# A change to a kernel

A Trainium2 kernel in raw Bass. Each change is traced through the code before it is run; then its result is given, and at the end why.

## The inputs

From the reference program:

~~~python
D_MODEL = 1024
BATCH = 1
SEQ = 512
DEPTH = 2
DEC_BATCH = 8
DEC_SEQ = 1
PAST_LEN = 2048
PAGE_SIZE = 128
N_A_LAYERS = DEPTH // 2
N_B_LAYERS = DEPTH - N_A_LAYERS
D_FF = 2816
HG_HEADS = 8
HG_DK = D_MODEL // HG_HEADS
HG_DV = D_MODEL // HG_HEADS
HG_CHUNK = 64
MLA_HEADS = 8
QK_NOPE = 128
QK_ROPE = 64
V_HEAD = 128
KV_RANK = 256
Q_RANK = 384
ROPE_THETA = 10000.0
Q_BLOCK = 128
EPS = 1e-6
SM_SCALE = (QK_NOPE + QK_ROPE) ** -0.5
kernel_name = 'hgrn2_mla_yoco_macaron_step'
_drawn_inputs = setup_inputs
def setup_inputs(seed: int = 0) -> dict:
    key = jax.random.key(seed)
    ks = iter(jax.random.split(key, 40))
    D = D_MODEL
    n_pages = PAST_LEN // PAGE_SIZE
    n_pool = (DEC_BATCH * n_pages * 5) // 4
    def nrm(shape, scale):
        return scale * jax.random.normal(next(ks), shape, jnp.float32)
    def gain(shape):
        return 1.0 + nrm(shape, 0.02)
    page_table = jax.random.permutation(next(ks), n_pool)[: DEC_BATCH * n_pages]
    page_table = page_table.reshape(DEC_BATCH, n_pages).astype(jnp.int32)
    return {
        'x_prompt': nrm((BATCH, SEQ, D), 1.0),
        'x_sample': nrm((DEC_BATCH, DEC_SEQ, D), 1.0),
        'c_prompt': nrm((BATCH, D), 1.0),
        'c_sample': nrm((DEC_BATCH, D), 1.0),
        'state_hgrn': nrm((N_A_LAYERS, DEC_BATCH, HG_HEADS, HG_DK, HG_DV), 0.5),
        'cache_ckv': nrm((n_pool, PAGE_SIZE, KV_RANK), 1.0),
        'cache_krope': nrm((n_pool, PAGE_SIZE, QK_ROPE), 1.0),
        'page_table': page_table,
        'w_ada': nrm((DEPTH, D, 9 * D), 0.5 * D ** -0.5),
        'b_ada': nrm((DEPTH, 9 * D), 0.02),
        'g_norm': gain((DEPTH, 3, D)),
        'w_ffn_gu': nrm((DEPTH, 2, D, 2 * D_FF), D ** -0.5),
        'w_ffn_down': nrm((DEPTH, 2, D_FF, D), D_FF ** -0.5),
        'hg_w_in': nrm((N_A_LAYERS, D, 4 * D), D ** -0.5),
        'hg_lb': nrm((N_A_LAYERS + 1, D), 0.5),
        'hg_g_out': gain((N_A_LAYERS, D)),
        'hg_w_out': nrm((N_A_LAYERS, D, D), D ** -0.5),
        'kv_w_ada': nrm((D, 2 * D), 0.5 * D ** -0.5),
        'kv_b_ada': nrm((2 * D,), 0.02),
        'kv_g_norm': gain((D,)),
        'kv_w_down': nrm((D, KV_RANK + QK_ROPE), D ** -0.5),
        'kv_g_latent': gain((KV_RANK,)),
        'kv_w_uk': nrm((KV_RANK, MLA_HEADS, QK_NOPE), KV_RANK ** -0.5),
        'kv_w_uv': nrm((KV_RANK, MLA_HEADS, V_HEAD), KV_RANK ** -0.5),
        'q_w_down': nrm((N_B_LAYERS, D, Q_RANK), D ** -0.5),
        'q_g_norm': gain((N_B_LAYERS, Q_RANK)),
        'q_w_up': nrm((N_B_LAYERS, Q_RANK, MLA_HEADS, QK_NOPE + QK_ROPE), Q_RANK ** -0.5),
        'attn_w_out': nrm((N_B_LAYERS, MLA_HEADS * V_HEAD, D), (MLA_HEADS * V_HEAD) ** -0.5),
        'g_final': gain((D,)),
    }
def setup_inputs(seed=0):
    import zlib
    import numpy as np
    out = dict(_drawn_inputs(seed))
    spreads = {}
    factors = {'cache_ckv': 5.157,
     'cache_krope': 8.0,
     'g_norm': 3.114,
     'hg_g_out': 8.0,
     'kv_g_norm': 8.438,
     'kv_g_latent': 8.012,
     'q_g_norm': 8.0,
     'g_final': 2.732,
     'kv_b_ada': 2.759}
    for name, (base, spread) in spreads.items():
        noise = np.random.default_rng([zlib.crc32(name.encode()), seed]).standard_normal(out[name].shape)
        drawn = base * np.exp(spread * noise) if base else spread * noise
        out[name] = __import__('jax').numpy.asarray(drawn.astype(out[name].dtype))
    for name, factor in factors.items():
        out[name] = (out[name] * factor).astype(out[name].dtype)
    return out
~~~

## The kernel

This version passes the check below. Parts that the changes do not touch are left out, as marked.

~~~python
from contextlib import ExitStack, contextmanager
import concourse.bass as bass
from concourse import mybir
F32 = mybir.dt.float32
F32R = mybir.dt.float32r
U32 = mybir.dt.uint32
I32 = mybir.dt.int32
ALU = mybir.AluOpType
ACT = mybir.ActivationFunctionType
AX_X = mybir.AxisListType.X
P = 128
D = 1024
KD = D // P
NP = 512
NS = 8
NT = NP + NS
HT = NT // 2
NX = NT + 2
HIDDEN = (slice(0, HT), slice(HT, NT))
# ... lines 20 to 24 left out
H = 8
# ... lines 26 to 36 left out
RAW = 4
AHEAD = 2
SLOT = 2048
LAND = 64
ADA_K = 2
ADA_S = KD // ADA_K
# ... lines 43 to 45 left out
C_L0, C_KV, C_L1 = 0, 72, 88
NMOD = 160
V_NORM, V_FINAL, V_KVN, V_LAT, V_Q, V_HG, V_LB = 0, 48, 56, 64, 66, 69, 77
NVEC = 93
# ... lines 50 to 53 left out
ADA_FIRST = 2
LATE = 26
ADA_ROUNDS = {(0, 0): (3, 2), (0, 1): (3, 2), (1, 0): (3, 0), (1, 1): (0, 0)}
def _stream():
    def ffn(l, j):
        out = []
# ... lines 60 to 67 stand in the diff
class Tally:
    def __init__(self):
        self.n, self.per, self.i = {}, {}, None
    def add(self, key, by=1):
        self.n[key] = self.n.get(key, 0) + by
    def at(self, key, extra=0, times=1):
        v = self.n.get(key, 0) * times + extra
        if self.i is not None and self.per.get(key, 0):
            return self.i * (self.per[key] * times) + v
        return v
# ... lines 78 to 82 left out
    def loop(self, eng, count, per):
        before = dict(self.n)
# ... lines 85 to 88 left out
        for k in list(self.n):
            step = self.n[k] - before.get(k, 0)
# ... lines 91 to 115 stand in the diff
def build(nc, a, y_prompt, y_sample, st_prompt, st_sample, ckv_prompt, kr_prompt, ckv_sample, kr_sample):
    ctx = ExitStack()
    with ctx:
        at = [(nc.sbuf_base + 63) // 64 * 64]
# ... lines 120 to 136 left out
        def sem(name):
            return ctx.enter_context(nc.semaphore(name))
        x = place("x", [P, KD, NT])
        hn = at[0]
        hn_hi = place("hn_hi", [P, KD, NX], F32R)
        hn_lo = place("hn_lo", [P, KD, NX], F32R)
# ... lines 143 to 146 left out
        bias = place("bias", [P, NMOD])
        vec = place("vec", [P, NVEC])
# ... lines 149 to 156 left out
        ones = place("ones", [P, P])
        eps = place("eps", [P, 1])
# ... lines 159 to 168 left out
        idx = place("idx", [P, NS], I32)
# ... lines 170 to 183 left out
        sq = place("sq", [P, 2, NT])
        root = place("root", [P, NT])
        rstd = place("rstd", [P, NT])
        tn = place("tn", [P, 2, NT])
        ar = at[0] = scr + 16704
        end = nc.sbuf_usable_end
# ... lines 190 to 201 left out
        (og, gg, qs, fg, kk, vv), e3 = group(
            ar, ("og", [P, H, NT], F32), ("gg", [P, H, NT], F32), ("qs", [P, 2, NT], F32), ("fg", [P, 2, NT], F32),
            ("kk", [P, 2, NT], F32), ("vv", [P, 2, NT], F32))
        (sgs, s1), e19 = group(scr, ("sgs", [P, 2, NT], F32), ("s1", [P, NT], F32))
        sgx, s2 = sgs[:, 0, :], sgs[:, 1, :]
        (attn, vn, kn_n, tot), e4 = group(
# ... lines 208 to 214 stand in the diff
            after_hnb, ("z", [P, QK, NT], F32), ("zr", [P, NT], F32), ("nat", [P, 2, KV + ROPE], F32))
# ... lines 216 to 247 left out
        pair = [ps[:, 2 * b:2 * b + 2, 0:HT] for b in range(3)]
        def two(ap):
            return ap.rearrange("p (h n) -> p h n", h=2)
# ... lines 251 to 257 left out
        slot_used = sem("slot_multiplied")
# ... lines 259 to 268 left out
        chain = sem("vector_step")
# ... lines 270 to 273 left out
        sq_done = sem("squares_made")
        stats_done = sem("squares_summed")
        root_done = sem("root_taken")
        x_root_s = sem("sample_root_taken")
        amod_done = sem("modulation_ready")
# ... lines 279 to 285 stand in the diff
        up_read = sem("up_chunk_read")
        hid_done = sem("hidden_chunk_split")
        res_done = sem("residual_chunk_multiplied")
        x_upd = sem("x_chunk_updated")
# ... lines 290 to 294 left out
        i_read = sem("i_chunk_read")
        q_ready = sem("recurrent_query_ready")
        v_ready = sem("recurrent_value_ready")
        g_ready = sem("recurrent_gate_ready")
        g_read = sem("g_chunk_read")
        fk_done = sem("forget_and_key_made")
        att_done = [sem(f"att_bank_multiplied{j}") for j in range(2)]
        att_read = [sem(f"att_bank_read{j}") for j in range(2)]
# ... lines 303 to 361 left out
        ada_v = [a["w_ada"][l].rearrange("(k p) n -> p k n", p=P) for l in range(2)]
        kvada_v = a["kv_w_ada"].rearrange("(k p) n -> p k n", p=P)
# ... lines 364 to 367 left out
        hgo_v = a["hg_w_out"][0].rearrange("(k p) n -> p k n", p=P)
# ... lines 369 to 379 left out
        def _(sp):
# ... lines 381 to 389 left out
            def columns(view, col, width, k0=0, kn=KD):
                h = (kn + 1) // 2
                def loads(w):
                    d = w[:, 0:kn * width].rearrange("p (k n) -> p k n", k=kn)
                    return [(d[:, 0:h, :], view[:, k0:k0 + h, bass.ds(col, width)]),
                            (d[:, h:kn, :], view[:, k0 + h:k0 + kn, bass.ds(col, width)])]
                return slot(loads)
# ... lines 397 to 401 left out
            def ada(view, col, s):
                columns(view, col, D, ADA_K * s, ADA_K)
# ... lines 404 to 424 left out
            def hgrn_project(h, g0):
                def loads(w):
                    d = w.rearrange("p (k g n) -> p k g n", k=KD, g=2)
                    return [(d[:, :, g, :], hg_v[:, :, g0 + g, bass.ds(h * P, P)]) for g in range(2)]
                slot(loads)
# ... lines 430 to 432 left out
            ffn(0, 0, ada_v[0], ADA_FIRST * D)
            for g in range(2):
# ... lines 435 to 452 stand in the diff
                             kvd_v[:, :, KV:KV + ROPE]) for s in range(2)])
            ffn(1, 0, ada_v[1], 6 * D)
# ... lines 455 to 563 left out
        def _(pe):
            T = Tally()
            def split():
                T.add("lo")
                pe.wait_ge(split_done, T.at("lo"))
            def slabs(kn, width):
                b = T.n.get("slot", 0) % RAW
                return (w_hi[:, b, 0:kn * width].rearrange("p (k n) -> p k n", k=kn),
                        w_lo[b][:, 0:kn * width].rearrange("p (k n) -> p k n", k=kn))
# ... lines 573 to 579 left out
            def tile(m, halves, wh, wl, xh, xl, start, stop):
                for t in range(2):
                    mm = passes(m, t, halves[t], wh, wl, xh, xl, start, stop)
                return mm
            def chunk(m, halves, hi, lo, col, xh, xl, kn):
                for k in range(kn):
                    mm = tile(m, halves, hi[:, k, col:col + P], lo[:, k, col:col + P], xh[:, k, :], xl[:, k, :],
                              k == 0, k == kn - 1)
                return mm
# ... lines 589 to 607 left out
            def ada_comb():
                pe.wait_ge(rows_copied, T.at("ada"))
                if T.n.get("comb", 0) or T.i is not None:
                    pe.wait_ge(mods_added, T.at("comb"))
                for j in range(2):
                    mm = pe.transpose(ps[:, 7, j * P:(j + 1) * P], rows[:, j * P:(j + 1) * P], ident)
                mm.then_inc(comb_done, 1)
                T.add("comb")
# ... lines 616 to 632 left out
            def fresh_pair(hi, lo, xh, xl, stats, released=None):
# ... lines 634 to 654 left out
                ends = []
                for m in range(2):
                    c = slice(m * P, (m + 1) * P)
                    for k in range(KD):
# ... lines 659 to 672 stand in the diff
                pe.wait_ge(gate_read, T.at("up", 1))
                if first:
                    pe.wait_ge(x_upd, T.at("res", 1))
# ... lines 676 to 715 left out
            def ffn(l, j, xh, xl, hid, stats=True):
                due = False
                for half, mn in ((0, MFA), (1, MFB)):
# ... lines 719 to 737 left out
                    T.add("hid", mn)
# ... lines 739 to 760 stand in the diff
                    pe.wait_ge(att_read[b], T.at(f"att{b}", 1))
                    T.add("att")
                    T.add(f"att{b}")
                    return ps[:, 4 + b, :], att_done[b]
                for kind, j, n in events:
# ... lines 766 to 772 left out
                    elif kind == "tiles":
                        for idx in range(j, j + n):
                            c, k = divmod(idx, KD)
                            hi, lo = slabs(KD, 2 * P)
                            if k == 0:
# ... lines 778 to 787 left out
                                else:
                                    pe.wait_ge(f_read, T.at("proj", 1))
                            col = (c % 2) * P
                            mm = tile(c % 2, NORMED, hi[:, k, col:col + P], lo[:, k, col:col + P], hn_hi[:, k, :],
                                      hn_lo[:, k, :], k == 0, k == 7)
                            if k == 7:
                                mm.then_inc(slot_used if c % 2 else proj_mid, 1)
                                if c % 2:
# ... lines 796 to 807 stand in the diff
                        pe.wait_ge(fk_done, T.at("head", 1))
                        pe.wait_ge(q_ready, T.at("head", 1))
                        for c in range(4):
                            mm = pe.transpose(out[:, c * P:(c + 1) * P], vv[:, q, c * P:(c + 1) * P], ident)
                        mm.then_inc(done, 1)
# ... lines 813 to 840 left out
                    elif kind == "out":
# ... lines 842 to 849 left out
                        mm.then_inc(done, 1)
                    elif kind == "outs":
                        out, done = att()
                        pe.wait_ge(ss_done, T.at("head", 3, 2))
# ... lines 854 to 880 stand in the diff
            pe.transpose(ps[:, 5, 0:NVEC], vrow[:], ident[0:NVEC, 0:NVEC])
            pe.transpose(ps[:, 5, 128:128 + C_L1], brow0[:], ident[0:C_L1, 0:C_L1])
# ... lines 883 to 895 left out
            for _ in range(ADA_FIRST):
                for s in range(ADA_S):
                    ada(s)
# ... lines 899 to 912 stand in the diff
            pe.wait_ge(x_upd, T.at("res", 1))
            z_end, slot_end = fresh_pair(hi, lo, hn_hi, hn_lo, True, (x_upd, T.at("res", 2)))
            z_end.then_inc(z_done, 1)
            slot_end.then_inc(slot_used, 1)
# ... lines 917 to 1143 left out
                    mm = pe.matmul(o, wl, ol_hi[:, r, :, h], start=False, stop=(r == 1))
# ... lines 1145 to 1151 stand in the diff
                s, n = (slice(t * P, (t + 1) * P), P) if t < 4 else (slice(NP, NT), NS)
# ... lines 1153 to 1171 left out
        def _(act):
# ... lines 1173 to 1186 left out
            def ada(slab):
                split_hi()
                if slab == ADA_S - 1:
                    act.wait_ge(slot_used, T.at("slot", 1))
                    if T.n.get("ada", 0) or T.i is not None:
                        act.wait_ge(comb_done, T.at("ada"))
                    act.activation(rows[:], ps[:, 6, 0:ADA_W], ACT.Copy).then_inc(rows_copied, 1)
                    T.add("ada")
                T.add("slot")
# ... lines 1196 to 1206 left out
            def x_square(c, wait=None):
                if wait is not None:
                    act.wait_ge(*wait)
                if c >= 2:
                    act.wait_ge(xsq_added, T.at("xn", c - 1, KD - 1))
                act.activation(sq[:, c % 2, :], x[:, c, :], ACT.Square).then_inc(xsq_done, 1)
            def updated(c):
                return x_upd, T.at("res", 3 + c)
# ... lines 1215 to 1220 left out
            def scaled(c, xh):
                if c == 0:
                    act.wait_ge(amod_done, T.at("norm", 1))
                    T.add("norm")
                act.activation(xh[:, c, 0:NP], x[:, c, 0:NP], ACT.Copy, scale=amod[:, c, 0:1]).then_inc(aff_done, 1)
# ... lines 1226 to 1255 left out
            def out_projection(xh):
                for c in range(0, KD, 2):
                    split_hi()
                    T.add("slot")
                    for n in (c, c + 1):
# ... lines 1261 to 1266 stand in the diff
                    T.add("att")
                    T.add(f"att{b}")
                    return ps[:, 4 + b, :], att_done[b], T.at(f"att{b}"), att_read[b]
                for kind, j, n in events:
                    if kind in ("tiles", "fresh"):
                        if j in (0, LATE) or n == 16:
                            split_hi()
                        for c in range(4):
# ... lines 1275 to 1290 left out
                            else:
                                act.wait_ge(g_read, T.at("proj", 1))
                                act.wait_ge(q_ready, T.at("proj", 1))
                                hn = 0 if h is None else h + 1
                                act.activation(sgx.unsqueeze(1), gg[:, bass.ds(hn, 1), :], ACT.Sigmoid, bias=bcol[:, 4:5]
# ... lines 1296 to 1305 stand in the diff
                        act.activation(vn[:].rearrange("p c k -> p (c k)"), src, ACT.Copy).then_inc(read, 1)
                    elif kind == "kt":
                        src, done, count, read = att()
                        act.wait_ge(done, count)
                        act.activation(kn_n[:].rearrange("p c k -> p (c k)"), src, ACT.Copy).then_inc(read, 1)
                    elif kind == "outer":
                        src, done, count, read = att()
# ... lines 1313 to 1317 left out
                        mm.then_inc(read, 1)
                    elif kind == "out":
                        src, done, count, read = att()
                        act.wait_ge(done, count)
                        act.activation(og[:, bass.ds(h, 1), 0:NP], src.unsqueeze(1), ACT.Copy).then_inc(read, 1)
# ... lines 1323 to 1355 stand in the diff
            for _ in range(AHEAD):
                split_hi()
# ... lines 1358 to 1361 left out
            act.activation(vec[:], ps[:, 5, 0:NVEC], ACT.Copy).then_inc(start_c, 1)
# ... lines 1363 to 1371 left out
            for c in range(KD):
                x_square(c, (x_placed, KD + 1))
# ... lines 1374 to 1386 stand in the diff
                act.activation(dst, dst, ACT.Identity, bias=bcol[:, n % 3:n % 3 + 1]).then_inc(z_ready, 1)
            split_hi()
# ... lines 1389 to 1416 left out
            def att():
                b = T.n.get("att", 0) % 2
                T.add("att")
                T.add(f"att{b}")
                return ps[:, 4 + b, :], att_done[b], T.at(f"att{b}"), att_read[b]
# ... lines 1422 to 1509 left out
        def _(dve):
            T = Tally()
            def link(ins):
                ins.then_inc(chain, 1)
                T.add("chain")
                dve.wait_ge(chain, T.at("chain"))
# ... lines 1516 to 1540 left out
            def ada_slot():
                split_lo()
                T.add("slot")
            def split_act(src, hi, lo, done=None):
                link(dve.tensor_copy(hi, src))
                ins = dve.tensor_tensor(lo, src, hi, ALU.subtract)
                if done is not None:
                    ins.then_inc(done, 1)
# ... lines 1549 to 1556 left out
            def make_gate(base, factor):
                dve.wait_ge(mods_added, T.at("comb"))
                if T.n.get("res", 0):
                    dve.wait_ge(x_upd, T.at("res", 2, 2))
                link(dve.tensor_scalar(gate[:], mods[:, base:base + KD, :].rearrange("p c s -> p (c s)"), factor, None,
                                       ALU.mult))
# ... lines 1563 to 1572 left out
            def scaled(c, xh, xl):
                dve.wait_ge(aff_done, T.at("hn", c + 1))
                dve.scalar_tensor_tensor(xl[:, c, 0:NP], x[:, c, 0:NP], amod[:, c, 0:1], xh[:, c, 0:NP], ALU.mult,
                                         ALU.subtract).then_inc(hn_done, 1)
# ... lines 1577 to 1582 left out
            def norm(xh, xl):
                T.add("xn")
                dve.wait_ge(x_root_s, T.at("xn"))
                link(dve.reciprocal(rs8[:], root8[:]))
                samples(xh, xl)
                dve.wait_ge(x_root, T.at("xn"))
                dve.reciprocal(rstd[:, 0:NP], root[:, 0:NP])
                link(dve.memset(rstd[:, NP:NT], 1.0))
            def column(n, m):
                return dve.tensor_copy(bcol[:, n:n + 1], ps[:, 2 * m + 1, HT:HT + 1])
            def hidden(m, hid, col=None, fresh=None):
# ... lines 1594 to 1607 left out
                dve.tensor_tensor(two(hf[:]), pair[1], two(rstd[:]), ALU.mult).then_inc(up_read, 1)
                dve.wait_ge(up_read, T.at("up", 2))
                dve.wait_ge(silu_done, T.at("up", 1))
                link(dve.scalar_tensor_tensor(hf[:], hf[:], bcol[:, 2 + b:3 + b], sg[:, b, :], ALU.add, ALU.mult))
# ... lines 1612 to 1620 stand in the diff
                g0 = gate[:, bass.ds(c * SEQS, 1)]
                link(dve.tensor_tensor(t9[:, m, 0:NS], pair[m][:, 1, HT - NS:HT], gate[:, bass.ds(c * SEQS + 1, NS)],
# ... lines 1623 to 1628 left out
            def prepared(c, xh, xl):
                add_square(c)
                if xh is not None:
                    scaled(c, xh, xl)
# ... lines 1633 to 1647 left out
            def ffn(l, j, gate_base, hid, fresh=None, following=None, col=0):
                due = None
                for half, mn in ((0, MFA), (1, MFB)):
# ... lines 1651 to 1665 left out
                    else:
                        modulation(*following)
# ... lines 1668 to 1673 stand in the diff
                xh, xl = following[2:]
# ... lines 1675 to 1684 left out
            def hgrn_step(events, q, h, hnext, ada_col=None):
                def att():
                    b = T.n.get("att", 0) % 2
                    T.add("att")
                    T.add(f"att{b}")
                    return ps[:, 4 + b, :], att_done[b], T.at(f"att{b}"), att_read[b]
                for kind, j, n in events:
                    if kind in ("tiles", "fresh"):
# ... lines 1693 to 1721 left out
                    elif kind == "finish":
# ... lines 1723 to 1726 left out
                        elif j == 1:
# ... lines 1728 to 1730 left out
                            dve.tensor_scalar(kk[:, 1 - q, :], s2, ub, None, ALU.mult).then_inc(fk_done, 1)
                        else:
                            dve.wait_ge(act_part, T.at("proj", 2, 2))
                            g = gg[:, bass.ds(hnext, 1), :]
# ... lines 1735 to 1744 stand in the diff
                        src, done, count, read = att()
                        dve.wait_ge(done, count)
# ... lines 1747 to 1779 left out
                    elif kind == "outer":
# ... lines 1781 to 1783 left out
                        if j == 0:
                            dve.wait_ge(ss_in[q], T.at(f"head{q}", 16, 16))
                        for b in range(4):
                            t = 4 * j + b
                            ins = dve.scalar_tensor_tensor(ss[:, q, t, :], ss[:, q, t, :], fg[:, q, NP + t:NP + t + 1],
                                                           kvo[:, b, :], ALU.mult, ALU.add)
# ... lines 1790 to 1813 stand in the diff
                link(dve.reciprocal(tn[:, 1, :], root[:]))
# ... lines 1815 to 1818 left out
            dve.sem_inc(up_read, 1)
# ... lines 1820 to 1849 left out
            for c in range(KD):
                if c < KD - 1:
                    add_square(c)
# ... lines 1853 to 1866 stand in the diff
                    dve.wait_ge(z_done, 1 + 2 * (n // 3))
                else:
                    dve.wait_ge(slot_used, T.at("slot", 1))
# ... lines 1870 to 1908 left out
            def att():
                b = T.n.get("att", 0) % 2
                T.add("att")
                T.add(f"att{b}")
                return ps[:, 4 + b, :], att_done[b], T.at(f"att{b}"), att_read[b]
# ... lines 1914 to 2057 left out
_OUTS = [(1, NP, D), (NS, 1, D), (1, 1, H, P, P), (1, NS, H, P, P), (1, NP, KV), (1, NP, ROPE), (NS, 1, KV),
# ... lines 2059 to 2095 left out
    outs = [nc.dram_tensor(f"out_{i}", s, _mybir.dt.float32, kind="ExternalOutput").ap() for i, s in enumerate(_OUTS)]
# ... lines 2097 to 2099 left out
~~~

## The check

Each version is built for the chip and then run in the instruction-level simulator with its race detector on. The run must end, and the outputs must be finite and agree with the reference within bounds. A version can fail by a data race, a semaphore race, a deadlock, NaN or inf, wrong values, a read of memory that it has not written, or a refusal by the build. The simulator fills memory that was never written with NaN and refuses most reads of bytes that still belong to an earlier tile.

## Change 1, to the kernel above

~~~diff
--- before.py
+++ after.py
@@ -60,8 +60,8 @@
         for mn, rounds in zip((MFA, MFB), ADA_ROUNDS[l, j]):
             out += [SLOT, 0] * (ADA_S * rounds) + [SLOT] * (mn - ADA_S * rounds) + [mn // 2 * 256] * 8
         return out
-    hgrn = [SLOT, 0, 0, SLOT, 0, 0] + [SLOT, 0, SLOT, 0] * 7 + [0] * 2
-    return ([0] * (ADA_S * ADA_FIRST) + ffn(0, 0) + hgrn + [SLOT] * 4 + ffn(0, 1) + [SLOT, KD * P] + ffn(1, 0)
+    hgrn = [SLOT, 0, 0, SLOT, 0, 0] + [SLOT, 0, SLOT, 0] * 8
+    return ([0] * (ADA_S * ADA_FIRST) + ffn(0, 0) + hgrn + [SLOT] * 2 + ffn(0, 1) + [SLOT, KD * P] + ffn(1, 0)
             + [SLOT, KD * P] + [QK * 384, RK * 256, RK * 256] * 4 + [RK * D] + [SLOT] * 4 + ffn(1, 1))
 STREAM = _stream()
 SLOTS = len(STREAM)
@@ -91,25 +91,26 @@
             assert step == per.get(k, 0), (k, step, per.get(k, 0))
             self.n[k] = before.get(k, 0) + count * step
         self.per = {}
-def hgrn_events(project, slab=None):
-    t = (lambda a, n: [("tiles", a, n)]) if project else (lambda a, n: [])
-    ada = (lambda j: [("ada", slab + j, 0)]) if slab is not None else (lambda j: [])
-    comb = (lambda j: [("comb", j, 0)]) if slab == ADA_S - 2 else (lambda j: [])
+def hgrn_events(slab, normed=True):
+    t = lambda a, n: [("tiles", a, n)]
     g = lambda kind, j=0: [(kind, j, 0)]
-    fin = (lambda c: [("finish", c, 0)]) if project else (lambda c: [])
-    return (g("vt") + t(0, 3) + g("level", 0) + t(3, 3) + g("level", 1) + t(6, 3) + g("level", 2) + fin(0) + t(9, 3)
-            + g("level", 3) + t(12, 2) + g("outer", 0) + t(14, 2) + ada(0) + g("level", 4) + fin(1) + t(16, 2)
-            + g("level", 5) + t(18, 2) + g("outer", 1) + t(20, 2) + g("level", 6) + t(22, 2) + g("level", 7)
-            + t(24, 2) + g("kt") + t(26, 2) + g("state") + t(28, 2) + g("out") + t(30, 2) + ada(1)
-            + g("outs") + comb(0) + fin(3))
+    ada = lambda j: g("ada", slab + j)
+    norm = lambda kind: g(kind) if normed else []
+    comb = g("comb") if slab == ADA_S - 2 else []
+    return (g("vt") + t(0, 3) + g("level", 0) + t(3, 3) + g("level", 1) + t(6, 3) + g("level", 2) + g("finish", 0)
+            + t(9, 3) + g("level", 3) + t(12, 2) + g("outer", 0) + t(14, 2) + ada(0) + g("level", 4) + g("finish", 1)
+            + norm("square") + t(16, 2) + g("level", 5) + t(18, 2) + g("outer", 1) + t(20, 2) + g("level", 6) + t(22, 2)
+            + norm("stat") + g("level", 7) + t(24, 2) + g("outs", normed) + g("kt") + t(26, 2) + g("state") + norm("invert")
+            + t(28, 2) + g("out") + t(30, 2) + ada(1) + comb + g("finish", 3) + norm("apply") + g("end"))
 def last_events():
-    events, out, h = hgrn_events(False), [], 0
-    for e in events:
-        out.append(e)
-        if e[0] in ("level", "outer") and h < H - 1:
-            out.append(("norm", h, 0))
-            h += 1
-    return out + [("norm", n, 0) for n in range(h, H + 1)]
+    t = lambda a, n: [("first_out", a, n)]
+    g = lambda kind, j=0: [(kind, j, 0)]
+    return (g("vt") + t(0, 2) + g("level", 0) + t(2, 2) + g("level", 1) + t(4, 2) + g("level", 2) + t(6, 2)
+            + g("level", 3) + t(8, 2) + g("outer", 0) + t(10, 2) + g("level", 4) + g("square", 1) + t(12, 2) + g("level", 5)
+            + t(14, 2) + g("ada", 2) + g("outer", 1) + t(16, 2) + g("level", 6) + t(18, 2) + g("stat") + g("level", 7)
+            + g("outs", True) + t(20, 2) + g("kt") + t(22, 2) + g("state") + g("invert") + g("out") + g("apply")
+            + t(24, 2) + g("end") + g("square", 2) + t(26, 2) + g("stat") + g("stats") + g("invert") + g("apply", 2) + t(28, 4)
+            + g("ada", 3) + g("comb"))
 def project_events():
     return [("fresh", 0, 16), ("finish", 0, 0), ("ada", 0, 0), ("ada", 1, 0), ("finish", 1, 0), ("tiles", 16, 16),
             ("ada", 2, 0), ("ada", 3, 0), ("comb", 0, 0), ("finish", 3, 0)]
@@ -208,7 +209,6 @@
             scr + 8448, ("attn", [P, NP], F32), ("vn", [P, 4, P], F32), ("kn_n", [P, 4, P], F32),
             ("tot", [P, NP], F32))
         (o_hi, o_lo), _ = group(ar, ("o_hi", [P, H, NT], F32R), ("o_lo", [P, H, NT], F32R))
-        norm_root, norm_t = [kk[:, 0, :], vv[:, 0, :]], [qs[:, 0, :], fg[:, 0, :]]
         (ss,), e5 = group(lat, ("ss", [P, 2, NS, P], F32))
         (kvo, st), e6 = group(e5, ("kvo", [P, 4, P], F32), ("st", [P, 4, P], F32))
         (z, zr, nat), e7 = group(
@@ -279,7 +279,11 @@
         aff_done = sem("modulated_chunk")
         hn_done = sem("hn_chunk_split")
         hs_done = sem("hn_samples_split")
+        head_sq = sem("head_squared")
+        head_root = sem("head_root_taken")
+        head_root_s = sem("head_sample_root_taken")
         head_hi = sem("head_normed")
+        o_part = sem("out_chunk_multiplied")
         silu_done = sem("gate_silu_taken")
         gate_done = sem("gate_chunk_multiplied")
         gate_read = sem("gate_chunk_read")
@@ -435,18 +439,17 @@
                 hgrn_project(0, 2 * g)
                 ada(ada_v[0], 7 * D, 2 * g)
                 ada(ada_v[0], 7 * D, 2 * g + 1)
-            for n, (view, col) in enumerate(((ada_v[0], 8 * D), (kvada_v, 0), (kvada_v, D))):
-                for q in range(2):
-                    for g in range(2):
-                        hgrn_project(2 * n + q + 1, 2 * g)
-                        ada(view, col, 2 * q + g)
+            turns = [(ada_v[0], 8 * D), (kvada_v, 0), (kvada_v, D), (ada_v[1], 0)]
+            for h in range(1, H):
+                for g in range(2):
+                    hgrn_project(h, 2 * g)
+                    view, col = turns[(h - 1) // 2]
+                    ada(view, col, 2 * ((h - 1) % 2) + g)
             for g in range(2):
-                hgrn_project(7, 2 * g)
-                ada(ada_v[1], 0, g)
-            for s in range(2, ADA_S):
-                ada(ada_v[1], 0, s)
-            for m in range(4):
-                columns(hgo_v, m * 256, 256)
+                columns(hgo_v, g * 512, 512, 0, 4)
+                ada(ada_v[1], 0, 2 + g)
+            for g in range(2):
+                columns(hgo_v, g * 512, 512, 4, 4)
             ffn(0, 1, ada_v[1], D)
             columns(kvd_v, 0, 256)
             slot(lambda w: [(w[:, 0:KD * P].rearrange("p (k n) -> p k n", k=KD)[:, :, s * ROPE:(s + 1) * ROPE],
@@ -659,14 +662,6 @@
                         mm = passes(m, 1, NORMED[1], hi[:, k, c], lo[:, k, c], xh[:, k, :], xl[:, k, :], k == 0, k == KD - 1)
                     ends.append(mm)
                 return ends
-            def out_pair(hi, lo, xh, xl):
-                for k in range(KD):
-                    pe.wait_ge(head_hi, k + 1)
-                    ends = []
-                    for m in range(2):
-                        c = slice(m * P, (m + 1) * P)
-                        ends.append(tile(m, HIDDEN, hi[:, k, c], lo[:, k, c], xh[:, k, :], xl[:, k, :], k == 0, k == KD - 1))
-                return ends
             def hidden(xh, xl, fresh=False, combine=False, first=False, stats=True):
                 hi, lo = slabs(KD, 2 * P)
                 split()
@@ -739,22 +734,39 @@
                     down(mn // 2, hid)
                 if due:
                     ada_comb()
-            def out_projection(xh, xl, fresh):
+            def out_projection(xh, xl):
                 for s in range(4):
                     hi, lo = slabs(KD, 256)
                     split()
-                    if fresh and s == 0:
-                        pe.wait_ge(x_upd, T.at("res", 2))
-                        ends = out_pair(hi, lo, xh, xl)
                     for m in range(2):
-                        if fresh and s == 0:
-                            mm = ends[m]
-                        else:
-                            pe.wait_ge(x_upd, T.at("res", m + 1))
-                            mm = chunk(m, HIDDEN, hi, lo, m * P, xh, xl, KD)
-                        mm.then_inc(slot_used if m else res_done, 1)
+                        pe.wait_ge(x_upd, T.at("res", m + 1))
+                        chunk(m, HIDDEN, hi, lo, m * P, xh, xl, KD).then_inc(slot_used if m else res_done, 1)
                     T.add("slot")
                     T.add("res", 2)
+            def out_tile(c, k, k0):
+                hi, lo = slabs(4, 512)
+                if k == k0:
+                    if c % 4 == 0:
+                        split()
+                    pe.wait_ge(x_upd, T.at("res", c + 1))
+                col = (c % 4) * P
+                mm = tile(c % 2, HIDDEN, hi[:, k - k0, col:col + P], lo[:, k - k0, col:col + P], o_hi[:, k, :], o_lo[:, k, :],
+                          k == k0, k == k0 + 3)
+                if k == k0 + 3:
+                    mm.then_inc(slot_used if c % 4 == 3 else o_part, 1)
+                    if c % 4 == 3:
+                        T.add("slot")
+            def second_out():
+                for c in range(2):
+                    for k in range(4, 7):
+                        out_tile(c, k, 4)
+                pe.wait_ge(head_hi, H)
+                for c in range(2):
+                    out_tile(c, 7, 4)
+                for c in range(2, KD):
+                    for k in range(4, KD):
+                        out_tile(c, k, 4)
+                T.add("res", KD)
             def hgrn_step(events, q, first):
                 def att():
                     b = T.n.get("att", 0) % 2
@@ -796,12 +808,29 @@
                                     T.add("slot")
                                 if c == 3:
                                     T.add("proj")
-                    elif kind == "norm":
-                        hgrn_norm(j)
+                    elif kind == "first_out":
+                        for idx in range(j, j + n):
+                            c, k = divmod(idx, 4)
+                            if idx == 0:
+                                pe.wait_ge(i_read, T.at("proj"))
+                                pe.wait_ge(head_hi, 4)
+                            if idx == 4:
+                                pe.wait_ge(g_read, T.at("proj"))
+                            out_tile(c, k, 0)
+                            if idx == 31:
+                                T.add("res", KD)
                     elif kind == "ada":
                         ada(j)
                     elif kind == "comb":
                         ada_comb()
+                    elif kind == "stat":
+                        pe.wait_ge(head_sq, T.at("ns", 1))
+                        out, done = att()
+                        pe.matmul(out, ones[:], s1[:, 0:NP], start=True, stop=True).then_inc(done, 1)
+                        T.add("ns")
+                    elif kind == "stats":
+                        out, done = att()
+                        pe.matmul(out[:, 0:NS], ones[:], s1[:, NP:NT], start=True, stop=True).then_inc(done, 1)
                     elif kind == "vt":
                         out, done = att()
                         pe.wait_ge(v_ready, T.at("head", 1))
@@ -854,27 +883,11 @@
                         for b in range(NS):
                             mm = pe.matmul(out[:, b:b + 1], ss[:, q, b, :], qs[:, q, NP + b:NP + b + 1],
                                            start=True, stop=True)
+                        if j:
+                            mm = pe.matmul(out[:, NS:2 * NS], ones[:], s1[:, NP:NT], start=True, stop=True)
                         mm.then_inc(done, 1)
+                    elif kind == "end":
                         T.add("head")
-            def hgrn_norm(h):
-                if h == H:
-                    pe.wait_ge(root_done, T.at("root"))
-                    return
-                pe.wait_ge(sq_done, T.at("sq", 1))
-                if h == 0:
-                    pe.wait_ge(i_read, T.at("proj"))
-                    pe.wait_ge(g_read, T.at("proj"))
-                if h >= 2:
-                    pe.wait_ge(root_done, T.at("root", -1))
-                for t in range(2):
-                    mm = pe.matmul(pair[h % 2][:, t, :], ones[:], sq[:, h % 2, t * HT:(t + 1) * HT], start=True, stop=True)
-                mm.then_inc(stats_done, 1)
-                T.add("sq")
-                T.add("root")
-                if h < 2:
-                    ada(2 + h)
-                if h == 1:
-                    ada_comb()
             pe.wait_ge(s_in, 16 * 13)
             for c in range(KD):
                 pe.transpose(ps[:, 4, c * SEQS:(c + 1) * SEQS], cr[:, c * P:(c + 1) * P], ident[0:SEQS, 0:SEQS])
@@ -899,14 +912,14 @@
                 ada_comb()
             ffn(0, 0, hn_hi, hn_lo, hidden_a)
             hgrn_step(project_events(), 1, True)
-            per = {"slot": 8, "lo": 4, "ada": 1, "comb": 1, "proj": 2, "att": 30, "att0": 15, "att1": 15, "level": 16,
-                   "head": 2}
+            hgrn_step(hgrn_events(0, False), 0, False)
+            per = {"slot": 8, "lo": 4, "ada": 1, "comb": 1, "proj": 2, "att": 32, "att0": 16, "att1": 16, "level": 16,
+                   "head": 2, "ns": 2}
             with T.loop(pe, 3, per):
-                for q in range(2):
-                    hgrn_step(hgrn_events(True, 2 * q), q, False)
-            hgrn_step(hgrn_events(True, 0), 0, False)
+                for q in (1, 0):
+                    hgrn_step(hgrn_events(2 * q), q, False)
             hgrn_step(last_events(), 1, False)
-            out_projection(o_hi, o_lo, True)
+            second_out()
             ffn(0, 1, hn_hi, hn_lo, hidden_a)
             hi, lo = slabs(KD, 256)
             split()
@@ -1145,7 +1158,7 @@
             mm.then_inc(slot_used, 1)
             T.add("slot")
             pe.wait_ge(os_split, 1)
-            out_projection(hn_hi, hn_lo, False)
+            out_projection(hn_hi, hn_lo)
             ffn(1, 1, hnb_hi, hnb_lo, hidden_b)
             def turn_y(w):
                 half, t = divmod(w, 5)
@@ -1261,6 +1274,14 @@
                         x_square(n, updated(n))
                         scaled(n, xh)
                 T.add("res", KD)
+            def second_out(xh):
+                for c in range(KD):
+                    if c % 4 == 0:
+                        split_hi()
+                        T.add("slot")
+                    x_square(c, updated(c))
+                    scaled(c, xh)
+                T.add("res", KD)
             def hgrn_step(events, q, h):
                 def att():
                     b = T.n.get("att", 0) % 2
@@ -1296,10 +1317,39 @@
                                                ).then_inc(act_part, 1)
                                 T.add("slot")
                                 T.add("proj")
-                    elif kind == "norm":
-                        hgrn_norm(j)
+                    elif kind == "first_out":
+                        if j in (0, 24):
+                            split_hi()
+                        if j in (14, 28):
+                            T.add("slot")
+                        if j == 28:
+                            T.add("res", KD)
                     elif kind == "ada":
                         ada(j)
+                    elif kind == "square":
+                        act.wait_ge(fk_done, T.at("proj", 0 if j else 1))
+                        if j == 2:
+                            act.wait_ge(head_hi, H - 1)
+                            for b in range(2):
+                                act.wait_ge(att_read[b], T.at(f"att{b}", 1))
+                        act.nop(nofuse=True)
+                        act.activation(s1[:].unsqueeze(1), og[:, bass.ds(h if j == 2 else h - 1, 1), :], ACT.Square
+                                       ).then_inc(head_sq, 1)
+                        T.add("ns")
+                    elif kind == "stat":
+                        src, done, count, read = att()
+                        act.wait_ge(done, count)
+                        act.activation(s2[:, 0:NP], src, ACT.Sqrt, scale=1.0 / P, bias=eps[:, 0:1]).then_inc(read, 1)
+                        b0 = (T.n["att"] - 1) % 2
+                        act.wait_ge(read, T.at(f"att{b0}", 1))
+                        act.sem_inc(head_root, 1)
+                    elif kind == "stats":
+                        src, done, count, read = att()
+                        act.wait_ge(done, count)
+                        act.activation(s2[:, NP:NT], src[:, 0:NS], ACT.Sqrt, scale=1.0 / P, bias=eps[:, 0:1]).then_inc(read, 1)
+                        b0 = (T.n["att"] - 1) % 2
+                        act.wait_ge(read, T.at(f"att{b0}", 1))
+                        act.sem_inc(head_root_s, 1)
                     elif kind == "vt":
                         src, done, count, read = att()
                         act.wait_ge(done, count)
@@ -1323,33 +1373,17 @@
                     elif kind == "outs":
                         src, done, count, read = att()
                         act.wait_ge(done, count)
+                        if j:
+                            act.activation(s2[:, NP:NT], src[:, NS:2 * NS], ACT.Sqrt, scale=1.0 / P, bias=eps[:, 0:1]
+                                           ).then_inc(head_root_s, 1)
                         act.activation(og[:, bass.ds(h, 1), NP:NT], src[:, 0:NS].unsqueeze(1), ACT.Copy).then_inc(read, 1)
                         b0 = (T.n["att"] - 1) % 2
                         act.wait_ge(read, T.at(f"att{b0}", 1))
                         act.sem_inc(outs_read, 1)
+                    elif kind == "end":
                         T.add("head")
                     elif kind in ("level", "state"):
                         att()
-            def hgrn_norm(h):
-                if h in (0, H - 1):
-                    act.wait_ge(att_read[0], T.at("att0", 1))
-                    act.wait_ge(att_read[1], T.at("att1", 1))
-                if h == 0:
-                    act.wait_ge(g_ready, T.at("proj"))
-                if h < H:
-                    if h >= 2:
-                        act.wait_ge(stats_done, T.at("sq", -1))
-                    act.activation(sq[:, h % 2, :], og[:, h, :], ACT.Square).then_inc(sq_done, 1)
-                    T.add("sq")
-                if h >= 1:
-                    g = h - 1
-                    act.wait_ge(stats_done, T.at("sq", 0 if h == H else -1))
-                    if g >= 2:
-                        act.wait_ge(head_hi, g - 1)
-                    act.activation(two(norm_root[g % 2]), pair[g % 2], ACT.Sqrt, scale=1.0 / P, bias=eps[:, 0:1]
-                                   ).then_inc(root_done, 1)
-                if h < 2:
-                    ada(2 + h)
             act.sem_inc(gate_read, 1)
             for j in range(2):
                 act.sem_inc(att_read[j], 1)
@@ -1374,13 +1408,13 @@
                 scaled(c, hn_hi)
             ffn(0, 0, hn_hi)
             hgrn_step(project_events(), 1, None)
-            per = {"slot": 8, "split": 8, "ada": 1, "proj": 2, "att": 30, "att0": 15, "att1": 15, "head": 2}
+            hgrn_step(hgrn_events(0, False), 0, 0)
+            per = {"slot": 8, "split": 8, "ada": 1, "proj": 2, "att": 32, "att0": 16, "att1": 16, "head": 2, "ns": 2}
             with T.loop(act, 3, per) as i:
-                for q in range(2):
-                    hgrn_step(hgrn_events(True, 2 * q), q, i * 2 + q)
-            hgrn_step(hgrn_events(True, 0), 0, 6)
+                for q in (1, 0):
+                    hgrn_step(hgrn_events(2 * q), q, i * 2 + (2 - q))
             hgrn_step(last_events(), 1, 7)
-            out_projection(hn_hi)
+            second_out(hn_hi)
             ffn(0, 1, hn_hi)
             def biased(n, dst):
                 act.wait_ge(z_read, n + 1)
@@ -1612,9 +1646,12 @@
                 split_act(hf[:], hi, lo, hid_done)
                 T.add("up")
                 T.add("slot")
-            def residual(c, m):
-                if m == 0:
-                    dve.wait_ge(res_done, T.at("res", 1))
+            def residual(c, m, done=None):
+                if done is not None:
+                    dve.wait_ge(*done)
+                elif m == 0:
+                    T.add("even")
+                    dve.wait_ge(res_done, T.at("even"))
                 else:
                     dve.wait_ge(slot_used, T.at("slot", 1))
                 xc = x[:, bass.ds(c, 1), :]
@@ -1668,6 +1705,27 @@
                         down(True, *following[2:])
                 if due is not None:
                     add_mods(due)
+            def out_chunk(c):
+                if c % 4 < 3:
+                    T.add("part")
+                    residual(c, c % 2, (o_part, T.n["part"]))
+                else:
+                    residual(c, 1)
+                    T.add("slot")
+                if c == KD - 1:
+                    T.add("res", KD // 2)
+            def second_out(*following):
+                modulation(*following)
+                xh, xl = following[2:]
+                for c in range(KD):
+                    if c % 4 == 0:
+                        split_lo()
+                    out_chunk(c)
+                    if c % 2 == 0:
+                        if c:
+                            prepared(c - 1, xh, xl)
+                        prepared(c, xh, xl)
+                scaled(KD - 1, xh, xl)
             def out_projection(gate_base, *following):
                 make_gate(gate_base, 1.0)
                 modulation(*following)
@@ -1735,10 +1793,34 @@
                             dve.scalar_tensor_tensor(g, g, bcol[:, 4:5], sgx.unsqueeze(1), ALU.add, ALU.mult
                                                      ).then_inc(g_ready, 1)
                             T.add("proj")
-                    elif kind == "norm":
-                        hgrn_norm(j)
+                    elif kind == "first_out":
+                        if j == 0:
+                            make_gate(C_L0 + 40, 1.0)
+                        if j in (6, 10):
+                            split_lo(int(j == 10))
+                        elif j == 24:
+                            split_lo()
+                        for c in range(KD):
+                            if j <= 4 * c + 3 < j + n:
+                                out_chunk(c)
                     elif kind == "ada":
                         ada_slot()
+                    elif kind in ("stat", "stats"):
+                        att()
+                    elif kind == "invert":
+                        dve.wait_ge(head_root, T.at("ns", 1))
+                        dve.reciprocal(s2[:, 0:NP], s2[:, 0:NP])
+                    elif kind == "apply":
+                        n = h if j == 2 else h - 1
+                        dve.wait_ge(head_root_s, T.at("ns", 1))
+                        link(dve.reciprocal(s2[:, NP:NT], s2[:, NP:NT]))
+                        head = bass.ds(n, 1)
+                        link(dve.tensor_tensor(s1[:].unsqueeze(1), og[:, head, :], s2.unsqueeze(1), ALU.mult))
+                        link(dve.scalar_tensor_tensor(s1[:].unsqueeze(1), s1[:].unsqueeze(1), vec[:, bass.ds(n + V_HG, 1)],
+                                                      gg[:, head, :], ALU.mult, ALU.mult))
+                        dve.nop(nofuse=True)
+                        split_act(s1[:].unsqueeze(1), o_hi[:, head, :], o_lo[:, head, :], head_hi)
+                        T.add("ns")
                     elif kind == "comb":
                         add_mods(ada_col)
                     elif kind == "level":
@@ -1790,24 +1872,9 @@
                         ins.then_inc(ss_done, 1)
                     elif kind in ("vt", "kt", "out", "outs"):
                         att()
-                        if kind == "outs":
-                            T.add("head")
-                            T.add(f"head{q}")
-            def hgrn_norm(h):
-                if h < 2:
-                    ada_slot()
-                if h >= 1:
-                    g = h - 1
-                    dve.wait_ge(root_done, T.at("root", g + 1))
-                    link(dve.reciprocal(rstd[:], norm_root[g % 2]))
-                    link(dve.tensor_tensor(norm_t[0], og[:, g, :], rstd[:], ALU.mult))
-                    link(dve.scalar_tensor_tensor(norm_t[1], norm_t[0], vec[:, V_HG + g:V_HG + g + 1],
-                                                  gg[:, g, :], ALU.mult, ALU.mult))
-                    split_act(norm_t[1], o_hi[:, g, :], o_lo[:, g, :], head_hi)
-                if h == 1:
-                    add_mods(C_L1)
-                if h == H:
-                    T.add("root", H)
+                    elif kind == "end":
+                        T.add("head")
+                        T.add(f"head{q}")
             def small_norm(chunks, n, gain, hi, lo):
                 dve.wait_ge(root_done, T.at("root", 1))
                 T.add("root")
@@ -1853,14 +1920,14 @@
                 scaled(c, hn_hi, hn_lo)
             ffn(0, 0, C_L0 + 16, hidden_a, (hn_hi, hn_lo), (C_L0 + 24, V_NORM + 8, hn_hi, hn_lo), C_L0 + 8 * ADA_FIRST)
             hgrn_step(project_events(), 1, None, 0, C_L0 + 56)
-            per = {"slot": 8, "split": 8, "hi": 4, "comb": 1, "proj": 2, "att": 30, "att0": 15, "att1": 15, "head": 2,
-                   "head0": 1, "head1": 1, "chain": 24}
+            hgrn_step(hgrn_events(0, False), 0, 0, 1)
+            per = {"slot": 8, "split": 8, "hi": 4, "comb": 1, "proj": 2, "att": 32, "att0": 16, "att1": 16, "head": 2,
+                   "head0": 1, "head1": 1, "ns": 2, "chain": 32}
             with T.loop(dve, 3, per) as i:
-                for q in range(2):
-                    hgrn_step(hgrn_events(True, 2 * q), q, i * 2 + q, i * 2 + (q + 1), i * 8 + (C_L0 + 64))
-            hgrn_step(hgrn_events(True, 0), 0, 6, 7)
-            hgrn_step(last_events(), 1, 7, None)
-            out_projection(C_L0 + 40, C_L0 + 48, V_NORM + 16, hn_hi, hn_lo)
+                for q in (1, 0):
+                    hgrn_step(hgrn_events(2 * q), q, i * 2 + (2 - q), i * 2 + (3 - q), i * 8 + (C_L0 + 64))
+            hgrn_step(last_events(), 1, 7, None, C_L1)
+            second_out(C_L0 + 48, V_NORM + 16, hn_hi, hn_lo)
             ffn(0, 1, C_L0 + 64, hidden_a, (hn_hi, hn_lo), (C_KV, V_KVN, hn_hi, hn_lo), C_L1 + 8)
             def latent(n, dst, m):
                 if m == 0 and n in (0, 3):
~~~

### Trace

1. The hunks in order.
- STREAM: eight [SLOT,0,SLOT,0] groups, then two SLOT instead of four.
- `hgrn_events`, `last_events`: new events square, stat, stats, invert, apply, end, first_out; `outs` moves ahead of `kt`.
- `norm_root`, `norm_t` removed.
- Semaphores `head_sq`, `head_root`, `head_root_s`, `o_part` added.
- SP: `hg_w_out` arrives as four slots of 4 k-chunks by 512 columns.
- PE: `out_pair`, `hgrn_norm` removed; `out_tile`, `second_out`, stat and stats matmuls added (banks 0 to 3, and 4/5).
- ACT: Square into `s1`, Sqrt into `s2`.
- DVE: invert and apply on `s1`/`s2`, `out_chunk`, `second_out`, counter `even`.
- Loops: one step peeled in front, order q = 1, 0; new `per` values.

2. Stream. The old hgrn part was 6+28+2 = 36 entries plus 4, so 40. The new one is 6+32 = 38 plus 2, also 40. SP issues six for head 0, 7·4 = 28 for heads 1 to 7, then hgo, ada, hgo, ada, then two hgo. This matches entry by entry. A slab holds 4·512 = 2048 = SLOT. Ada pieces: heads 1 and 2 take 8·D in slabs 0,1 and 2,3; heads 3, 4 and 5, 6 take the kv pairs; head 7 takes layer 1 slabs 0,1, and the last step slabs 2,3. `slab == ADA_S - 2` puts the comb at q = 1, so the columns are 64, 72, 80, then C_L1. Agrees.

3. Bank parity. A normal step has vt, 8 levels, 2 outers, kt, state, out, outs = 15, plus stat = 16. The peeled step has 15, leaving att0 = 8, att1 = 7; the loop adds 32, 16, 16 a trip. The last step has 18 with the second stat and stats. All three engines call att() for stat and stats. DVE chain gains reciprocal, tensor_tensor, scalar_tensor_tensor and the link in `split_act`: 4 a head, 24 + 8 = 32. The `ns` step is 2 on each engine. The assertion on `per` is met.

4. Head handshake. In the first trip h = 1, ACT squares `og[h - 1]` = head 0 and raises `head_sq` to 1; PE waits `T.at("ns", 1)` = 1. `head_root` becomes 1 after ACT waits for its own read. Trip 1, q = 0, has h = 4 and handles head 3, with all counts at 4. The loop ends with h = 6 handling head 5, count 6; the last step handles 6 and 7, count 8. `head_root_s` gains one from each `outs` with j true (seven) and one from stats, so 8. The peeled step passes False and adds none. Counts agree.

5. Can `s1` be overwritten while read? Square waits `fk_done` at proj + 1, raised by DVE finish 1 of this step, which lies behind the former apply in DVE's program. In the last step the count is proj + 0, already reached before apply of head 5. Does anything else hold ACT? ACT first waits for the result of outer 0. PE issues that after level 2, whose bank is that of level 0, and `att_read` for it comes from DVE's read, after that apply. Closed. Square 2 waits `head_hi >= H - 1`, so head 6 has been split. PE's reads of `s1`: DVE writes `s1` only after `head_root_s`, which follows the outs or stats matmul.

6. `s2`: Sqrt writes 0:NP and the outs Sqrt writes NP:NT; DVE inverts the two parts separately behind their semaphores. The prompt reciprocal is not linked, and the next Vector instruction may be the sample reciprocal, which is. The Vector page says Vector work can read stale data without a semaphore, but that one intervening Vector op removes it; the linked reciprocal stands between and its wait follows. Where ACT next fills `s1` or `s2` for the forget gate is in left-out lines; chunk 1 ends at tile 15, behind level 2 on PE, so the ordering of step 5 covers it.

7. Aliasing. `o_hi` and `o_lo` start at `ar`, as do `og` and `gg`, each 8·520·4 = 16640 bytes, a multiple of 64. Thus `o_hi[:, n]` is `og[:, n]` and `o_lo[:, n]` is `gg[:, n]`. Does apply destroy an input it still needs? It moves `og` through `s1`, then multiplies `gg`, each linked, and only then splits from `s1`. ACT's Square of that head came before `head_root`. Other heads lie elsewhere; PE reads qs, kk, vv, not these two. Safe.

8. First half of the product. Chunk c uses pair c % 2. Tile 0 waits `i_read`, tile 4 `g_read`, for the last projection in each pair. `head_hi >= 4` covers k = 0..3. The release wait `T.at("res", c + 1)` fits the base of 2 implied by ACT's `res + 3 + c`: chunk 2 needs value 3, the update of chunk 0. Tile 15 ends a slot in t(14,2), before ada 2; tile 31 ends the next before ada 3. ACT adds slot at 14 and 28, DVE at c = 3 and 7. Same counts.

9. Splits run two slots ahead: j = 6 and 10 split the second hgo slot in halves, the ada event its partner, j = 24 the third, ada 3 the fourth. ACT's high parts come at j = 0 and 24. PE's first splits in `second_out` are therefore produced before DVE waits on its chunks. No cycle.

10. `second_out` reads heads 4 to 6 with no `head_hi` wait. Is head 6 ready? PE's second stat waits for `head_sq` 8, whose Square waited for `head_hi` 7. Head 7 has its own wait at 8. The open groups of c = 0 and 1 are in banks 0,1 and 2,3, so neither start clears the other. In outs, the added matmul starts in the same bank as finished single matmuls; the PSUM page says a first matmul clears bits and not data, so the values stay.

11. Residual counts: `o_part` gives 6 per half and DVE waits 1..12; c = 3 and 7 use `slot_used`. `even` counts the former pairs, first wait 1 as before. DVE adds res 4 per half, doubled by `T.at("res", 2, 2)`; PE and ACT add 8. Squares 0..6 are added and chunk 7 is only scaled, as the opening norm does. `sq` is rewritten by ACT only after `x_upd`, behind apply of head 7. The place of `t9` is left out, so its overlap with live buffers cannot be checked.

12. `outs` before `kt`: `T.add("head")` moves to `end`, and the printed finish 3 uses proj, not head. `ss_done` follows outer 1, still earlier. PE's later tiles stand behind `out`, so rewriting `qs` stays ordered.

13. The riskiest new access is DVE writing `o_hi` over `og`, together with the shared `s1`; `head_root_s`, the links and the `head_hi` wait close it. Nothing printed fails, and the left-out scratch places keep some doubt. Forecast: it passes.

Verdict before the run: it passes the check (chance of passing: 74 in 100).

### Result

The version passed the check. It also gave the right result on a Trainium2 chip.

## Why change 1 passed

A near version deadlocked:

~~~text
DeadlockException: Deadlock detected!
simulate(): machine quiescent with 26 timeline(s) still parked — deadlock:
  core 0 I-11831: parked on SemWait { wait: SyncWait { sync_type: semaphore, id: 159, ant_name: Some("att_bank_read0"), wait_mode: sem_ge_imm, wait_value: Some(66), wait_reg: None }, receive_overhead_ns: 12 }
  core 0 I-1467: parked on SemWait { wait: SyncWait { sync_type: semaphore, id: 110, ant_name: Some("slot_multiplied"), wait_mode: sem_ge_imm, wait_value: Some(220), wait_reg: None }, receive_overhead_ns: 0 }
[cut]
~~~

From that version to this one:

~~~diff
--- before.py
+++ after.py
@@ -1333,4 +1333,5 @@
                             for b in range(2):
                                 act.wait_ge(att_read[b], T.at(f"att{b}", 1))
+                        act.nop(nofuse=True)
                         act.activation(s1[:].unsqueeze(1), og[:, bass.ds(h if j == 2 else h - 1, 1), :], ACT.Square
                                        ).then_inc(head_sq, 1)
@@ -1346,6 +1347,8 @@
                         src, done, count, read = att()
                         act.wait_ge(done, count)
-                        act.activation(s2[:, NP:NT], src[:, 0:NS], ACT.Sqrt, scale=1.0 / P, bias=eps[:, 0:1]
-                                       ).then_inc(head_root_s, 1)
+                        act.activation(s2[:, NP:NT], src[:, 0:NS], ACT.Sqrt, scale=1.0 / P, bias=eps[:, 0:1]).then_inc(read, 1)
+                        b0 = (T.n["att"] - 1) % 2
+                        act.wait_ge(read, T.at(f"att{b0}", 1))
+                        act.sem_inc(head_root_s, 1)
                     elif kind == "vt":
                         src, done, count, read = att()
@@ -1816,4 +1819,5 @@
                         link(dve.scalar_tensor_tensor(s1[:].unsqueeze(1), s1[:].unsqueeze(1), vec[:, bass.ds(n + V_HG, 1)],
                                                       gg[:, head, :], ALU.mult, ALU.mult))
+                        dve.nop(nofuse=True)
                         split_act(s1[:].unsqueeze(1), o_hi[:, head, :], o_lo[:, head, :], head_hi)
                         T.add("ns")
~~~

Banks 4 and 5 are handed back by count. In `att()`, PE takes one only after `pe.wait_ge(att_read[b], T.at(f"att{b}", 1))`, so every `att()` needs one `att_read` increment. This rule comes from the code.

The change adds two kinds of use, `stat` and `stats`. The uses up to the last step number 15 + 3·32 = 111, and that step makes 18. `stats` is the last of these 129, at index 128, so it falls on bank 4 as the 65th use of `att0`. With the opening `act.sem_inc(att_read[j], 1)`, full release is 66.

In the passing version the sample Sqrt ends in `.then_inc(read, 1)`. ACT then waits for that count and raises `head_root_s` with a separate `sem_inc`. The near version put `.then_inc(head_root_s, 1)` on the Sqrt and never released the bank. `att_read0` therefore stopped at 65, and the message shows a wait on `att_read0` for exactly 66. The parked instruction is likely the next PE use of bank 4; the message does not name its engine. The `slot_multiplied` wait for 220 is likely a consequence.

`outs` also raises `head_root_s` from a Sqrt, but its following Copy releases the bank. The two added nops do not change these counts; what they do is not shown by this message.

The trace in hindsight. Steps 3 and 4 came nearest: the parity recounts to 15, then 32 a trip, then 18, and `head_root_s` to 7 + 1 = 8.

Step 3 checked only that every engine calls `att()` for `stat` and `stats`, and step 4 followed the release for `stat` alone. No step checked that the Sqrt of `stats` raises `read`, the point on which the near version broke, so the pass was reached without closing that risk.

Steps 5, 9 and 12 lean partly on left-out level, split and finish lines, and step 11 left the place of `t9` open. The simulator pass settles these for that run, and the separate chip result was right.

To carry over. When a change adds a use of a counted PSUM bank, check that each new use raises that bank's release semaphore once, apart from any result semaphore, and compare the last total with the next wait.
